# A change to a kernel

A Trainium2 kernel in raw Bass. Each change is traced through the code before it is run; then its result is given, and at the end why.

## The inputs

From the reference program:

~~~python
D_MODEL = 1024
BATCH = 1
SEQ = 256
DEPTH = 1
HEAD_DIM = D_MODEL // 8
DN_HEADS = 4
DN_DK = HEAD_DIM
DN_DV = HEAD_DIM
DN_CONV = 4
DN_CHUNK = 64
FOX_HEADS = 4
FOX_HD = HEAD_DIM
FOX_BLOCK = 128
MOE_EXPERTS = 32
MOE_TOPK = 4
MOE_FF = D_MODEL
MOE_BLOCK = 128
SWIGLU_LIMIT = 7.0
SWIGLU_ALPHA = 1.702
N_MOD = 6
RMS_EPS = 1e-6
L2_EPS = 1e-6
DN_QKV = DN_HEADS * (2 * DN_DK + DN_DV)
DN_W = DN_HEADS * DN_DV
FOX_W = FOX_HEADS * FOX_HD
IN_SIZES = (DN_QKV, DN_W, DN_HEADS, DN_HEADS, 3 * FOX_W, FOX_HEADS, D_MODEL, D_MODEL)
N_IN = sum(IN_SIZES)
kernel_name = "hybrid_deltanet_fox_moe_adaln"
_drawn_inputs = setup_inputs
def setup_inputs(seed: int = 0) -> dict:
    key = jax.random.key(seed)
    ks = jax.random.split(key, 24)
    f32 = jnp.float32
    nrm = jax.random.normal
    x = nrm(ks[0], (BATCH, SEQ, D_MODEL), f32)
    c = nrm(ks[1], (BATCH, D_MODEL), f32)
    w_ada = nrm(ks[2], (DEPTH, D_MODEL, N_MOD * D_MODEL), f32) * (0.5 * D_MODEL ** -0.5)
    b_ada = 0.02 * nrm(ks[3], (DEPTH, N_MOD * D_MODEL), f32)
    g_norm1 = 1.0 + 0.02 * nrm(ks[4], (DEPTH, D_MODEL), f32)
    w_in = nrm(ks[5], (DEPTH, D_MODEL, N_IN), f32) * D_MODEL ** -0.5
    conv_w = nrm(ks[6], (DEPTH, DN_CONV, DN_QKV), f32) * DN_CONV ** -0.5
    a_log = jnp.log(jax.random.uniform(ks[7], (DEPTH, DN_HEADS), f32, 1.0, 16.0))
    dt = jnp.exp(jax.random.uniform(ks[8], (DEPTH, DN_HEADS), f32, math.log(1e-3), math.log(1e-1)))
    dt_bias = jnp.log(jnp.expm1(dt))
    g_onorm = 1.0 + 0.02 * nrm(ks[9], (DEPTH, DN_DV), f32)
    b_fgate = jax.random.uniform(ks[10], (DEPTH, FOX_HEADS), f32, 1.0, 4.0)
    w_o_delta = nrm(ks[11], (DEPTH, DN_W, D_MODEL), f32) * DN_W ** -0.5
    w_o_fox = nrm(ks[12], (DEPTH, FOX_W, D_MODEL), f32) * FOX_W ** -0.5
    w_out = nrm(ks[13], (DEPTH, D_MODEL, D_MODEL), f32) * D_MODEL ** -0.5
    g_norm2 = 1.0 + 0.02 * nrm(ks[14], (DEPTH, D_MODEL), f32)
    w_router = nrm(ks[15], (DEPTH, D_MODEL, MOE_EXPERTS), f32) * D_MODEL ** -0.5
    b_router = 0.01 * nrm(ks[16], (DEPTH, MOE_EXPERTS), f32)
    w_gate_up = nrm(ks[17], (DEPTH, MOE_EXPERTS, D_MODEL, 2 * MOE_FF), f32) * D_MODEL ** -0.5
    b_gate_up = 0.01 * nrm(ks[18], (DEPTH, MOE_EXPERTS, 2 * MOE_FF), f32)
    w_down = nrm(ks[19], (DEPTH, MOE_EXPERTS, MOE_FF, D_MODEL), f32) * MOE_FF ** -0.5
    b_down = 0.01 * nrm(ks[20], (DEPTH, MOE_EXPERTS, D_MODEL), f32)
    g_final = 1.0 + 0.02 * nrm(ks[21], (D_MODEL,), f32)
    return {"x": x, "c": c, "w_ada": w_ada, "b_ada": b_ada, "g_norm1": g_norm1, "w_in": w_in,
            "conv_w": conv_w, "a_log": a_log, "dt_bias": dt_bias, "g_onorm": g_onorm, "b_fgate": b_fgate,
            "w_o_delta": w_o_delta, "w_o_fox": w_o_fox, "w_out": w_out, "g_norm2": g_norm2,
            "w_router": w_router, "b_router": b_router, "w_gate_up": w_gate_up, "b_gate_up": b_gate_up,
            "w_down": w_down, "b_down": b_down, "g_final": g_final}
def setup_inputs(seed=0):
    import zlib
    import numpy as np
    out = dict(_drawn_inputs(seed))
    spreads = {}
    factors = {'g_norm1': 2.874,
     'g_onorm': 4.882,
     'b_gate_up': 55.644,
     'b_down': 64.0,
     'g_final': 7.412,
     'g_norm2': 6.842,
     'b_router': 7.585}
    for name, (base, spread) in spreads.items():
        noise = np.random.default_rng([zlib.crc32(name.encode()), seed]).standard_normal(out[name].shape)
        drawn = base * np.exp(spread * noise) if base else spread * noise
        out[name] = __import__('jax').numpy.asarray(drawn.astype(out[name].dtype))
    for name, factor in factors.items():
        out[name] = (out[name] * factor).astype(out[name].dtype)
    return out
~~~

## The kernel

This version passes the check below. Parts that the changes do not touch are left out, as marked.

~~~python
from contextlib import ExitStack
import concourse.bass as bass
from concourse import mybir
F32 = mybir.dt.float32
U32 = mybir.dt.uint32
F32R = mybir.dt.float32r
ALU = mybir.AluOpType
ACT = mybir.ActivationFunctionType
AX = mybir.AxisListType
P = 128
BIG = 1e30
def mask_columns():
    kept = [("ident", P), ("iota_slot", 64), ("iota_expert", 32), ("rms_eps", 1), ("ones", P), ("before", P),
            ("bias_row", 64), ("fold", 32)]
    early = [("cum_chunk", P), ("suffix_chunk", P), ("cum_all_ones", 2 * P),
             ("outside_strict", P), ("outside_incl_t", P), ("fox_open", P), ("fox_outside", P)]
    early += [(f"level{s}", P) for s in range(6)]
    out = []
    for pack in (kept, early):
        at, d = 0, {}
        for name, w in pack:
            d[name] = (at, w)
# ... lines 23 to 25 left out
def layer_kernel(nc, x, c, w_ada, b_ada, g_norm1, w_in, conv_w, a_log, dt_bias, g_onorm, b_fgate,
                 w_o_delta, w_o_fox, w_out, g_norm2, w_router, b_router, w_gate_up, b_gate_up,
                 w_down, b_down, g_final, kept_masks, early_masks, out):
    T, D = x.shape[1], x.shape[2]
    KD = D // P
    TT = T // P
    HD = g_onorm.shape[1]
    H = a_log.shape[1]
    CH = 64
    NCH = T // CH
    E = w_router.shape[2]
    FF = w_down.shape[2]
    SLOTS = 64
    PAIRS = E // 2
    TOPK = 4
    SCALE = float(HD) ** -0.5
    LIMIT, ALPHA = 7.0, 1.702
    EPS = 1e-6
    UNIT = 2048
    NSTREAM = 8
    LEVELS = 6
    QKV = 3 * H * HD
    W = H * HD
    COL_Z = QKV
    COL_SMALL = COL_Z + W
    COL_FOX = COL_SMALL + 2 * H
    COL_F = COL_FOX + 3 * W
    COL_GATES = COL_F + H
    (KEPT, NKEPT), (EARLY, NEARLY) = mask_columns()
    with ExitStack() as ctx:
        ring_at = -(-nc.sbuf_base // 32) * 32
        ring = ctx.enter_context(nc.sbuf_tensor("ring", [P, 20, UNIT], F32))
        PERSIST = 12234 + 32 + 64 + 256 + 256 + 1024
        kept_at = -(-nc.sbuf_base // 32) * 32
        kept = ctx.enter_context(nc.sbuf_tensor("kept", [P, PERSIST], F32))
        assert kept_at == ring_at + 4 * 20 * UNIT
        assert nc.sbuf_base == kept_at + 4 * PERSIST
        bias_r = ctx.enter_context(nc.sbuf_tensor("bias_r", [P, 2, 512], F32R))
        sel_r = ctx.enter_context(nc.sbuf_tensor("sel_r", [P, 2, P], F32R))
        ps = ctx.enter_context(nc.psum_tensor("ps", [P, 8, 512], F32))
        def rounded(name, at, n):
            return nc.alloc_sbuf_tensor_at(name, [P, n], F32R, offset=at)[:, :]
        sems = {}
        def S(name):
            if name not in sems:
                sems[name] = ctx.enter_context(nc.semaphore(name))
            return sems[name]
        flat = ring[:, :, :].rearrange("p u n -> p (u n)")
        def arena(at, n):
            return flat[:, NSTREAM * UNIT + at:NSTREAM * UNIT + at + n]
        def keep(at, n):
            return kept[:, at:at + n]
        def arena_r(name, at, n):
            return rounded(name, ring_at + 4 * (NSTREAM * UNIT + at), n)
# ... lines 80 to 123 left out
        qkv = arena(8228, 3072).rearrange("p (m n) -> p m n", n=T)
        qn, kn, vT = qkv[:, 0:4, :], qkv[:, 4:8, :], qkv[:, 8:12, :]
        fqk = arena(11300, 2048).rearrange("p (m n) -> p m n", n=T)
        fv = arena(13348, 1024).rearrange("p (t n) -> p t n", t=TT)
        masks_early = arena(14372, NEARLY)
        gb = arena(16292, 2048).rearrange("p (t h n) -> p t h n", t=TT, h=2 * H)
        kbx = arena(18340, 1024).rearrange("p (t h n) -> p t h n", t=TT, h=H)
        vb = arena(19364, 1024).rearrange("p (t h n) -> p t h n", t=TT, h=H)
        kd = arena(20388, 1024).rearrange("p (t h n) -> p t h n", t=TT, h=H)
        attn_t = arena(21412, 1024).rearrange("p (t h n) -> p t h n", t=TT, h=H)
        tmp = arena(22436, 2048)
        Lm = arena(5120, 1024).rearrange("p (t h n) -> p t h n", t=TT, h=H)
        Mm = arena(6144, 1024).rearrange("p (t h n) -> p t h n", t=TT, h=H)
        Rm = arena(7168, 1024).rearrange("p (t h n) -> p t h n", t=TT, h=H)
        Xm = arena(16292, 1024).rearrange("p (t h n) -> p t h n", t=TT, h=H)
        Um = arena(17316, 1024).rearrange("p (t h n) -> p t h n", t=TT, h=H)
        dec_l = arena(22436, 1024).rearrange("p (t h n) -> p t h n", t=TT, h=H)
        dec_a = arena(23460, 1024).rearrange("p (t h n) -> p t h n", t=TT, h=H)
        u_sb = dec_l
        w_t = dec_a
        state = Lm[:, 0]
        vnew = Mm
        o_sb = Rm
        exg = keep(o + 1257, 1024).rearrange("p (h n) -> p h n", h=H)
        oaT = arena(12324, 1024).rearrange("p (h n) -> p h n", h=H)
        obT = arena(11300, 1024).rearrange("p (h n) -> p h n", h=H)
        def km(name):
            a, w = KEPT[name]
            return masks_kept[:, a:a + w]
        def em(name, w=None):
            a, w0 = EARLY[name]
            return masks_early[:, a:a + (w or w0)]
        ident = km("ident")
        _at = [0]
        def sm(n):
            _at[0] += n
            assert _at[0] <= 704
            return small[:, _at[0] - n:_at[0]]
# ... lines 162 to 192 left out
        BCVEC = {"c": 0, "b_ada": KD, "g1": 7 * KD, "g2": 8 * KD, "conv": 9 * KD, "go": 9 * KD + 48}
# ... lines 194 to 196 left out
        def vec(name, i=0, n=1):
            return vecs[:, BCVEC[name] + i:BCVEC[name] + i + n]
        def extra_rounds(eng, one_round):
            eng.wait_ge(S("rounds_ready"), 1)
            n = eng.value_load(rounds_u[0:1, 0:1], min_val=0, max_val=T // SLOTS - 1)
            with eng.If(n > 0):
                with eng.Fori(1, n + 1) as q:
                    one_round(q)
            return n
        def wait_past_first(eng, sem, count):
            if not (isinstance(count, int) and count == 0):
                eng.wait_ge(sem, count)
        def bank(b, a=0, n=512):
            return ps[:, b, a:a + n]
        win3 = w_in[0].rearrange("(k p) n -> p k n", p=P)
        def ada_unit(part, k):
            return w_ada[0, k * P:(k + 1) * P, part * UNIT:(part + 1) * UNIT], None
        def win_unit(col):
            return win3[:, :, col:col + 256], ("p (k n) -> p k n", dict(k=KD))
        def rows_unit(w, r0, kk):
            return (w[0, r0:r0 + kk * P, :].rearrange("(k p) n -> p k n", p=P), ("p (k n) -> p k n", dict(k=kk)))
        UNITS = [("ada0", k, ada_unit(0, k)) for k in range(KD)]
# ... lines 219 to 228 left out
        NUNITS = len(UNITS)
        UNIT_AT = {(name, i): n for n, (name, i, _) in enumerate(UNITS)}
        WHOLE = 1
        SPLIT = [("dn", u) for u in range(WHOLE, 6)] + [("fqk", u) for u in range(4)]
        SPLIT += [("fv", u) for u in range(2)] + [("z", u) for u in range(2)]
        BEFORE_GATES = len(SPLIT)
        SPLIT += [("gates", u) for u in range(6)]
        HI_BUF = [n % 2 for n in range(BEFORE_GATES)] + [0, 1, 1, 1, 2, 2]
        HI_PREV = [max([j for j in range(n) if HI_BUF[j] == b], default=None) for n, b in enumerate(HI_BUF)]
        hi_bufs = [arena_r(f"w_hi{b}", at, UNIT) for b, at in enumerate((0, UNIT, 22440))]
        def hi_buf_r(n):
            return hi_bufs[HI_BUF[n]].rearrange("p (k n) -> p k n", k=KD)
        def unit_sb(n):
            return ring[:, n % NSTREAM, :]
        lo_slots = [rounded(f"w_lo{k}", ring_at + 4 * UNIT * k, UNIT) for k in range(NSTREAM)]
        def unit_r(n):
            return lo_slots[n % NSTREAM]
        def unit_arrived(pe, name, i):
            n = UNIT_AT[(name, i)]
            pe.wait_ge(S(f"slot_in{n % NSTREAM}"), 16 * (n // NSTREAM + 1))
            return unit_sb(n)
        STREAMED = [16 * len(range(k, NUNITS, NSTREAM)) for k in range(NSTREAM)] + [0] * 12
        def expert_chunk_sem(u):
            return S(f"slot_in{u}")
        block = ctx.enter_context(nc.Block())
        @block.sync
        def _(sp):
            def stream(n):
                _, _, (src, view) = UNITS[n]
                if n >= NSTREAM:
                    sp.wait_ge(S("unit_used"), n - NSTREAM + 1)
                dst = unit_sb(n)
                if view:
                    dst = dst.rearrange(view[0], **view[1])
                sp.dma_start(dst, src).then_inc(S(f"slot_in{n % NSTREAM}"), 16)
# ... lines 264 to 281 left out
            def load_gu(e, par, u):
                src = w_gate_up[0, e, u * 2 * P:(u + 1) * 2 * P, :].rearrange("(p k) n -> p (k n)", k=2)
                s0 = par * KD + 2 * u
                sp.dma_start(flat[:, s0 * UNIT:(s0 + 2) * UNIT], src).then_inc(expert_chunk_sem(s0), 16)
            def load_dn(e, j):
                src = w_down[0, e, j * 4 * P:(j + 1) * 4 * P, :].rearrange("(p k) n -> p (k n)", k=4)
                s0 = 16 + 2 * j
                sp.dma_start(flat[:, s0 * UNIT:(s0 + 2) * UNIT], src).then_inc(expert_chunk_sem(s0), 16)
# ... lines 290 to 309 left out
            def next_gu(I, i, par, us=range(4)):
                for u in us:
                    sp.wait_ge(S("gu_used"), I * 16 + (par * KD - 16 + 2 * u + 2))
                    load_gu(i * 2 + par, par, u)
            def next_dn(I, i, par, js=range(2)):
                for j in js:
                    sp.wait_ge(S("dn_used"), I * 8 + (par * 4 - 4 + 2 * j + 2))
                    load_dn(i * 2 + par, j)
            def load_round(I0, first):
# ... lines 319 to 322 left out
                if first:
# ... lines 324 to 326 left out
                    next_dn(I0 + 1, 1, 0)
                with sp.Fori(2 if first else 1, PAIRS - 3) as i:
                    next_gu(I0 + i, i, 0)
                    next_dn(I0 + (i - 1), i - 1, 1)
# ... lines 331 to 344 left out
            def one_round(q):
                load_round(q * PAIRS, False)
# ... lines 347 to 350 left out
        def _(pe):
            def mm(dst, lhsT, rhs, start, stop):
                return pe.matmul(dst, lhsT, rhs, start=start, stop=stop, skip_group_check=True)
# ... lines 354 to 361 left out
            def ada(part, b, ks=range(KD)):
                for k in ks:
                    w = unit_arrived(pe, f"ada{part}", k)
                    for q in range(4):
                        last = mm(ps[32 * q:32 * q + 32, b, :], cb[:, k, :], w[:, 512 * q:512 * q + 512],
                                  k == 0, k == KD - 1)
                    last.then_inc(S("unit_used"), 1)
            def mod_transposes(part, b):
                pe.wait_ge(S("mod_rows_sb"), part + 1)
                if part == 1:
                    pe.wait_ge(S("run_in"), 64)
                    for k in range(2):
                        pe.transpose(bank(5, 256 + 16 * k, 12), run_rows[0:12, k:256:2], ident[0:12, 0:12])
                for s in range(4):
                    last = pe.transpose(bank(b, s * P, P), mod_rows[:, s * P:(s + 1) * P], ident)
                if part > 0:
                    rows = slice(64, P) if part == 1 else slice(0, 64)
                    runs = mod_rows.rearrange("p (u n k) -> p u k n", u=2, k=2)
                    for j in range(4):
                        last = pe.transpose(bank(5, j * 64, 64), runs[rows, j // 2, j % 2, :], ident[rows, rows])
                last.then_inc(S("mod_cols_ps"), 1)
            pe.wait_ge(S("cb_ready"), 1)
            ada(0, 4, range(2))
            pe.wait_ge(S("xsq_ready"), 1)
            for k in range(KD):
                last = mm(bank(5, 0, T), km("ones"), tmp.rearrange("p (k n) -> p k n", k=KD)[:, k, :],
                          k == 0, k == KD - 1)
            last.then_inc(S("xss_ps"), 1)
            ada(0, 4, range(2, KD))
            mod_transposes(0, 6)
            nproj = [0]
            def three_passes(dst, stat, mov, k):
                for i, (a, b) in enumerate(((0, 0), (0, 1), (1, 0))):
                    last = mm(dst, stat[a], mov[b], k == 0 and i == 0, k == KD - 1 and i == 2)
                return last
            def bank_free(n):
                if 1 < n < 8:
                    pe.wait_ge(S("conv_ready"), n - 1)
                elif n >= 8:
                    pe.wait_ge(S("proj_taken"), n - 7)
            def project_split(name, u, ms):
                n = nproj[0]
                b = n % 2
                ns = n - WHOLE
                lo = unit_r(UNIT_AT[(name, u)]).rearrange("p (k n) -> p k n", k=KD)
                if ns == 0:
                    pe.wait_ge(S("hT_split"), 1)
                hi = hi_buf_r(ns)
                if ms[0] == 0:
                    bank_free(n)
                for m in ms:
                    cols = slice(m * P, (m + 1) * P)
                    pe.wait_ge(S("split_lo"), 2 * ns + (2 if name == "fv" else m + 1))
                    for k in range(KD):
                        if name == "fv":
                            last = three_passes(bank(b, m * T, T), (hT_hi_r[:, k, cols], hT_lo_r[:, k, cols]),
                                                (hi[:, k, :], lo[:, k, :]), k)
                        else:
                            last = three_passes(bank(b, m * T, T), (hi[:, k, cols], lo[:, k, cols]),
                                                (hT_hi_r[:, k, :], hT_lo_r[:, k, :]), k)
                    if m == 0:
                        last.then_inc(S("half_used"), 1)
                return last
            def project(name, u, ms=(0, 1)):
                n = nproj[0]
                b = n % 2
                if (name, u) in SPLIT:
                    last = project_split(name, u, ms)
                    if ms[-1] == 1:
                        last.then_inc(S("unit_used"), 1)
                        nproj[0] += 1
                    return
                w = unit_arrived(pe, name, u).rearrange("p (k n) -> p k n", k=KD)
                if ms[0] == 0 and n >= 2:
                    bank_free(n)
                for m in ms:
                    for k in range(KD):
                        if n == 0 and m == 0 and k % 4 == 0:
                            pe.wait_ge(S("hT_low" if k == 0 else "hT_high"), 1)
                        lhsT, rhs = w[:, k, m * P:(m + 1) * P], (hT_first if n < WHOLE else hT)[:, k, :]
                        last = mm(bank(b, m * T, T), lhsT, rhs, k == 0, k == KD - 1)
                if ms[-1] == 1:
                    last.then_inc(S("unit_used"), 1)
                    nproj[0] += 1
# ... lines 446 to 448 left out
            for k in range(KD):
                last = three_passes(ps[0:12, 2, 0:T], (wsmall_hi_r[:, k, :], wsmall_lo_r[:, k, :]),
                                    (hT_hi_r[:, k, :], hT_lo_r[:, k, :]), k)
            last.then_inc(S("small_ps"), 1)
# ... lines 453 to 475 left out
            last.then_inc(S("cums_ps"), 1)
            for half in range(2):
                pe.wait_ge(S("qk_sq_ready"), half + 1)
                if half == 0:
                    pe.wait_ge(S("cums_taken"), 1)
                else:
                    pe.wait_ge(S("rowF_taken"), 1)
                for h in range(H):
                    last = mm(bank((2, 7, 5, 6)[2 * half + h // 2], (h % 2) * T, T), km("ones"),
                              tmp[:, half * 1024 + h * T:half * 1024 + (h + 1) * T], True, True)
                last.then_inc(S("qk_ss_ps"), 1)
                if half == 0:
                    project("fqk", 3)
            project("fv", 0)
            project("fv", 1)
            pe.wait_ge(S("unit_qk"), 2)
            pe.wait_ge(S("qk_ss_taken"), 1)
            for t in range(TT):
                for h in range(H):
                    last = pe.transpose(bank((2, 7)[t], h * P, P), kn[:, h, t * P:(t + 1) * P], ident)
            last.then_inc(S("tok_ps"), 1)
            pe.wait_ge(S("dec_ready"), 1)
            pe.wait_ge(S("exg_ready"), 1)
            for t in range(TT):
                for h in range(H):
                    last = pe.transpose(bank(3 + t, h * P, P), vT[:, h, t * P:(t + 1) * P], ident)
            last.then_inc(S("tok_ps"), 1)
            project("z", 0)
            project("z", 1)
            pe.wait_ge(S("tok_taken"), 1)
            for t in range(TT):
                for h in range(H):
                    a = kn[:, h, t * P:(t + 1) * P]
                    last = mm(bank((2, 7)[t], h * P, P), a, a, True, True)
            last.then_inc(S("pairs_ps"), 1)
            pe.wait_ge(S("tok_taken"), 2)
            pe.wait_ge(S("unit_qk"), 1)
            for t in range(TT):
                for h in range(H):
                    last = mm(bank(3 + t, h * P, P), kn[:, h, t * P:(t + 1) * P], qn[:, h, t * P:(t + 1) * P],
                              True, True)
            last.then_inc(S("pairs_ps"), 1)
            pe.wait_ge(S("rowF_taken"), 1)
            ada(1, 5)
            mod_transposes(1, 6)
            pe.wait_ge(S("X1_ready"), 1)
            for t in range(TT):
                for h in range(H):
                    last = pe.transpose(bank((2, 7)[t], h * P, P), Xm[:, t, h, :], ident)
            last.then_inc(S("U1_ps"), 1)
            project("gates", 0)
            pe.wait_ge(S("mod_cols_taken"), 2)
            pe.wait_ge(S("attn_ready"), 1)
            for s in range(1, LEVELS):
                pe.wait_ge(S("U_ready"), s)
                pe.wait_ge(S("M_ready"), s)
                if s in (2, 3):
                    pe.wait_ge(S("fox_s_taken"), s - 1)
                if s == 5:
                    pe.wait_ge(S("fox_pt_ready"), 1)
                for t in range(TT):
                    for h in range(H):
                        last = mm(bank((2, 7)[t], h * P, P), Mm[:, t, h, :], Um[:, t, h, :], True, True)
                last.then_inc(S("R_ps"), 1)
                project("gates", s, (0,))
                pe.wait_ge(S("R_ready"), s)
                if s > 1:
                    pe.wait_ge(S("X_ready"), s - 1)
                for t in range(TT):
                    for h in range(H):
                        last = mm(bank(5 + t, h * P, P), Xm[:, t, h, :], Rm[:, t, h, :], True, True)
                last.then_inc(S("XR_ps"), 1)
                if s < LEVELS - 1:
                    for t in range(TT):
                        for h in range(H):
                            last = mm(bank(3 + t, h * P, P), Rm[:, t, h, :], Xm[:, t, h, :], True, True)
                    last.then_inc(S("RX_ps"), 1)
                if s == 1:
                    for h in range(H):
                        last = mm(bank((2, 7)[h // 2], (h % 2) * T, T), fqk[:, h, P:T], fqk[:, H + h, :], True, True)
                    last.then_inc(S("fox_ps"), 1)
                if s == 2:
                    for h in range(H):
                        last = mm(bank(2, h * P, P), fqk[:, h, 0:P], fqk[:, H + h, 0:P], True, True)
                    last.then_inc(S("fox_ps"), 1)
                if s == 4:
                    pe.wait_ge(S("fox_p_ready"), 1)
                    for h in range(H):
                        pe.transpose(bank((2, 7)[h // 2], (h % 2) * T, P), fox_p0[:, h, :], ident)
                        last = pe.transpose(bank((2, 7)[h // 2], (h % 2) * T + P, P), fox_p1[:, h, 0:P], ident)
                    last.then_inc(S("fox_ps"), 1)
                if s == 5:
                    for h in range(H):
                        last = pe.transpose(bank(2, h * P, P), fox_p1[:, h, P:T], ident)
                    last.then_inc(S("fox_ps"), 1)
                project("gates", s, (1,))
            pe.wait_ge(S("U_ready"), LEVELS)
            pe.wait_ge(S("fox_pt_ready"), 2)
            for t in range(TT):
                for h in range(H):
                    last = mm(bank((2, 7)[t], h * P, P), Um[:, t, h, :], vb[:, t, h, :], True, True)
            last.then_inc(S("uw_ps"), 1)
            for t in range(TT):
                for h in range(H):
                    last = mm(bank(3 + t, h * P, P), kbx[:, t, h, :], Um[:, t, h, :], True, True)
            last.then_inc(S("uw_ps"), 1)
            for h in range(H):
                b = 5 + h // 2
                mm(bank(b, (h % 2) * T, T), fv[:, 0, h * P:(h + 1) * P], fox_pt0[:, h, :], True, False)
                last = mm(bank(b, (h % 2) * T + P, P), fv[:, 1, h * P:(h + 1) * P], fox_pt1[:, h, :], False, True)
            last.then_inc(S("fox_ps"), 1)
            pe.wait_ge(S("uw_taken"), 1)
            pe.wait_ge(S("uw_taken"), 2)
            pe.wait_ge(S("qd_ready"), 1)
            pe.wait_ge(S("hT_whole"), 1)
            between_state = {1: lambda: project("gates", LEVELS, (1,)), 2: lambda: project("gates", LEVELS + 1, (1,)),
                             3: lambda: ada(2, 6, range(3, 6))}
            between_vnew = {0: lambda: project("gates", LEVELS, (0,)), 1: lambda: project("gates", LEVELS + 1, (0,)),
                            2: lambda: ada(2, 6, range(3)), 3: lambda: ada(2, 6, range(6, KD))}
            for n in range(NCH):
                t, r = n // 2, (n % 2) * CH
                rows = slice(r, r + CH)
                toks = slice(n * CH, (n + 1) * CH)
                if n > 0:
                    pe.wait_ge(S("state_ready"), n)
                    for h in range(H):
                        last = mm(ps[rows, 2, h * P:(h + 1) * P], w_t[:, t, h, rows], state[:, h, :], True, True)
                    last.then_inc(S("ws_ps"), 1)
                    for h in range(H):
                        mm(ps[rows, 3 + t, h * P:(h + 1) * P], qn[:, h, toks], state[:, h, :], h == 0, False)
                    between_state[n]()
                pe.wait_ge(S("vnew_ready"), n + 1)
                if n < NCH - 1:
                    for h in range(H):
                        last = mm(bank(7, h * P, P), kd[rows, t, h, :], vnew[rows, t, h, :], True, True)
                    last.then_inc(S("ds_ps"), 1)
                if n == 0:
                    for h in range(H):
                        mm(ps[rows, 3, h * P:(h + 1) * P], attn_t[rows, t, h, rows], vnew[rows, t, h, :], h == 0, True)
                elif n % 2:
                    cols = rows if n == 1 else slice(0, P)
                    for h in range(H):
                        last = mm(ps[cols, 3 + t, h * P:(h + 1) * P], attn_t[:, t, h, cols], vnew[:, t, h, :],
                                  False, True)
                    last.then_inc(S("o_ps"), 1)
# ... lines 621 to 624 left out
            def out_branch(w, o, b, g, sem):
                for m in (2 * g, 2 * g + 1):
                    for k in range(H):
                        last = mm(bank(b, (m % 2) * T, T), w[k // 2][:, k % 2, m * P:(m + 1) * P], o[:, k, :],
                                  k == 0, k == H - 1)
                last.then_inc(S(sem), 1)
# ... lines 631 to 653 left out
            def token_sums(g):
                for m in (2 * g, 2 * g + 1):
                    pe.wait_ge(S("x1_ready"), m + 1)
                    for t in range(TT):
                        last = mm(bank(2 * t + m // 4, (m % 4) * P, P), xT[:, m, t * P:(t + 1) * P], ident,
                                  m % 4 == 0, False)
                if g % 2 == 1:
                    last.then_inc(S("x1_summed"), 1)
            def raw_logits(half):
                for j in range(4):
                    last = mm(ps[32 * j:32 * j + 32, 5, 0:T], wrout[:, 4 * half + j, :], xT[:, 4 * half + j, :],
                              half == 0, half == 1)
                if half == 1:
                    last.then_inc(S("logits_ps"), 1)
# ... lines 668 to 695 left out
            def open_sums():
                pe.wait_ge(S("gate_w_ready"), 1)
                for t in range(TT):
                    last = pe.transpose(ps[0:E, 7, t * P:(t + 1) * P], gate_w[:, t, :], ident)
                last.then_inc(S("route_ps"), 1)
                pe.wait_ge(S("bdown_ready"), 1)
                for t in range(TT):
                    for d in range(2):
                        mm(bank(2 * t + d), scat[:, t * P:(t + 1) * P], ypair[:, d * 512:(d + 1) * 512],
                           False, False)
            def gather(n):
                pe.wait_ge(S("onehot_ready"), n)
                for half in range(2):
                    b = 7 - half
                    for kk in range(4):
                        k = 4 * half + kk
                        for t in range(TT):
                            last = mm(bank(b, kk * P, P), h2tok[:, t, k * P:(k + 1) * P], onehot[:, t, :],
                                      t == 0, t == TT - 1)
                    last.then_inc(S("xg_ps"), 1)
            def gate_up_bias(i, par):
                e = i * 2 + par
                pe.wait_ge(S("sel_ready"), e + 1)
                wait_past_first(pe, S("gate_ready"), e)
                wait_past_first(pe, S("up_ready"), e)
                for b in range(2):
                    mm(bank(4 + b), sel_r[:, par, :], bias_r[:, b, :], True, False)
            def gate_up(i, par, first=False):
                for k in range(KD):
                    if first and k == 4:
                        pe.wait_ge(S("xg_high_ready"), i + 1)
                    if k % 2 == 0:
                        pe.wait_ge(expert_chunk_sem(par * KD + k), i * 16 + (16 + STREAMED[par * KD + k]))
                    for q in range(4):
                        last = mm(ps[64 * (q % 2):64 * (q % 2) + 64, 4 + q // 2, :], xg[:, k, par * 64:par * 64 + 64],
                                  ring[:, par * KD + k, 512 * q:512 * q + 512], False, k == KD - 1)
                    last.then_inc(S("gu_used"), 1)
            def act_transposes(i, par):
                pe.wait_ge(S("act_ready"), i * 2 + (par + 1))
                fours = gate_a.rearrange("s (p k) -> s k p", k=4)
                for kk in range(4):
                    last = pe.transpose(bank(7, kk * P, P), fours[:, kk, :], ident)
                last.then_inc(S("act_t_ps"), 1)
            def down(i, par, early=False):
                e = i * 2 + par
                pe.wait_ge(S("act_t_ready"), e + 1)
                for k in range(KD):
# ... lines 743 to 749 left out
                    for d in range(2):
                        at = kk * 1024 + d * 512
                        last = mm(ps[64 * d:64 * d + 64, 6, :], lhsT, unit[:, at:at + 512], k == 0, k == KD - 1)
                    if k % 2 == 1:
                        last.then_inc(S("dn_used"), 1)
            def scat_transposes():
                for t in range(TT):
                    last = pe.transpose(bank(7, t * P, P), gated[:, t, :], ident)
                last.then_inc(S("scat_ps"), 1)
            def scatter():
                for t in range(TT):
                    for d in range(2):
                        last = mm(bank(2 * t + d), scat[:, t * P:(t + 1) * P], ypair[:, d * 512:(d + 1) * 512],
                                  False, False)
                last.then_inc(S("scattered"), 1)
            def last_scatter(I0):
                pe.wait_ge(S("scat_ready"), I0 + PAIRS)
                for d in range(2):
                    pe.wait_ge(S("y_moved"), I0 * 4 + (4 * PAIRS - 1 + d))
                    for t in range(TT):
                        last = mm(bank(2 * t + d), scat[:, t * P:(t + 1) * P], ypair[:, d * 512:(d + 1) * 512],
                                  False, True)
                        if t + d == 1:
                            last.then_inc(S("half_summed"), 1)
                last.then_inc(S("scattered"), 1)
# ... lines 775 to 802 left out
            def one_round(q):
                I0 = q * PAIRS
                gather(I0 + 1)
                pe.wait_ge(S("slots_taken"), 1)
                gate_up_bias(I0, 0)
                pe.wait_ge(S("xg_ready"), I0 + 1)
                pair(I0, True, True, opening=isinstance(q, int))
                with pe.Fori(1, PAIRS - 1) as i:
                    pair(I0 + i, False, True)
                pair(I0 + (PAIRS - 1), False, False)
                last_scatter(I0)
# ... lines 814 to 816 left out
        def _(act):
            chain = [0]
            def link(ins):
                chain[0] += 1
                ins.then_inc(S("act_chain"), 1)
                act.wait_ge(S("act_chain"), chain[0])
            A = act.activation
# ... lines 824 to 831 left out
            act.wait_ge(S("x_t"), 4)
            link(A(xTf[:, 1024:2048].rearrange("p (b n) -> p b n", b=2), ps[:, 2:4, :], ACT.Copy))
            act.wait_ge(S("xT_half"), 1)
            act.wait_ge(S("vecs_t"), 1)
# ... lines 836 to 839 left out
            def split_hi(n, m):
                name, u = SPLIT[n]
                w = unit_arrived(act, name, u).rearrange("p (k n) -> p k n", k=KD)
                cols = slice(m * P, (m + 1) * P)
                prev = HI_PREV[n]
                if HI_BUF[n] == 2 and prev is None:
                    act.wait_ge(S("attn_ready"), 1)
                elif prev is not None:
                    if m == 0 and name != "fv" and SPLIT[prev][0] != "fv":
                        act.wait_ge(S("half_used"), prev + 1)
                    else:
                        act.wait_ge(S("unit_used"), UNIT_AT[SPLIT[prev]] + 1)
                A(hi_buf_r(n)[:, :, cols], w[:, :, cols], ACT.Copy).then_inc(S("split_hi"), 1)
# ... lines 853 to 865 left out
            def take(name, u):
# ... lines 867 to 877 left out
                if name == "fv":
                    dst = fv[:, :, 256 * u:256 * u + 256]
                else:
                    dst = {"fqk": fqk, "z": zT, "gates": gates}[name][:, 2 * u:2 * u + 2, :]
                A(dst, src, f).then_inc(S("proj_taken"), 1)
            def silu_qkv(u):
                act.wait_ge(S("conv_ready"), u + 1)
                return A(qkv[:, 2 * u:2 * u + 2, :], qkv[:, 2 * u:2 * u + 2, :], ACT.Silu)
            for u in range(6):
                take("dn", u)
            act.wait_ge(S("small_ps"), 1)
            A(small_t[0:12, :], ps[0:12, 2, 0:T], ACT.Copy).then_inc(S("small_t_ready"), 1)
            for u in range(3):
                silu_qkv(u)
# ... lines 892 to 908 left out
            act.wait_ge(S("cums_ps"), 2)
            link(A(exg.rearrange("p (b h) n -> p b (h n)", b=2), ps[:, 3:5, :], ACT.Exp))
            A(eg, exg[:, :, CH - 1:T:CH], ACT.Copy).then_inc(S("exg_ready"), 1)
            take("fqk", 3)
            act.wait_ge(S("qk_ss_ps"), 2)
# ... lines 914 to 934 left out
            for s in range(1, LEVELS):
                act.wait_ge(S("R_ps"), s)
                A(Rm[:, 0], bank(2).rearrange("p (h n) -> p h n", h=H), ACT.Copy)
                A(Rm[:, 1], bank(7).rearrange("p (h n) -> p h n", h=H), ACT.Copy).then_inc(S("R_ready"), 1)
                if s < LEVELS - 1:
                    split_hi(BEFORE_GATES + s + 1, 0)
# ... lines 941 to 947 left out
                if s == 4:
                    act.wait_ge(S("fox_ps"), 3)
                    A(fox_pt0[:, 0:2, :], ps[:, 2, :].rearrange("p (h n) -> p h n", h=2), ACT.Copy)
                    A(fox_pt0[:, 2:4, :], ps[:, 7, :].rearrange("p (h n) -> p h n", h=2), ACT.Copy).then_inc(
                        S("fox_pt_ready"), 1)
                if s == 5:
# ... lines 954 to 958 left out
            act.wait_ge(S("uw_ps"), 1)
            A(u_sb[CH:P, 0], ps[CH:P, 2, :].rearrange("p (h n) -> p h n", h=H), ACT.Copy)
            A(u_sb[:, 1], bank(7).rearrange("p (h n) -> p h n", h=H), ACT.Copy).then_inc(S("uw_taken"), 1)
            act.wait_ge(S("uw_ps"), 2)
            A(w_t, ps[:, 3:5, :].rearrange("p t (h n) -> p t h n", h=H), ACT.Copy).then_inc(S("uw_taken"), 1)
            act.wait_ge(S("fox_ps"), 5)
            A(obT, ps[:, 5:7, :].rearrange("p b (h n) -> p (b h) n", h=2), ACT.Copy).then_inc(S("obT_ready"), 1)
            take("gates", LEVELS)
            take("gates", LEVELS + 1)
# ... lines 968 to 981 left out
            def runs_of(a):
                return a.rearrange("s (u p k) -> s u p k", u=2, k=2)
            def take_h2tok(t, b):
                dst = h2tok[:, t, 512 * b:512 * b + 512].rearrange("s (u k p) -> s u p k", u=2, k=2)
                return A(dst, runs_of(bank(2 * t + b)), ACT.Copy)
# ... lines 987 to 1005 left out
            act.wait_ge(S("gt2_ps"), 1)
            A(gt2_row.rearrange("p (b n) -> p b n", b=2), ps[:, 6:8, :], ACT.Copy).then_inc(S("gt2_taken"), 1)
            act.wait_ge(S("top_ready"), 1)
            for t in range(TT):
# ... lines 1010 to 1012 left out
            def take_xg(n):
                act.wait_ge(S("xg_ps"), n)
                for k in range(4):
                    last = A(xg[:, k, :], bank(7, k * P, P), ACT.Identity, scale=A2_runs[:, k:k + 1],
                             bias=B2_runs[:, k:k + 1])
                last.then_inc(S("xg_ready"), 1)
            def expert(i, par, more):
                e = i * 2 + par
                act.wait_ge(S("gate_ready"), e + 1)
                A(sig_a, gate_a, ACT.Sigmoid, scale=ALPHA).then_inc(S("sig_ready"), 1)
                if par == 1 and more:
                    take_xg(i * 2 + 3)
                act.wait_ge(S("act_t_ps"), e + 1)
                A(act_t, bank(7), ACT.Copy).then_inc(S("act_t_ready"), 1)
            def one_round(q):
                I0 = q * PAIRS
                take_xg(I0 * 2 + 1)
                for par in range(2):
                    expert(I0, par, True)
                with act.Fori(1, PAIRS - 1) as i:
                    for par in range(2):
                        expert(I0 + i, par, True)
                for par in range(2):
                    expert(I0 + (PAIRS - 1), par, False)
# ... lines 1037 to 1039 left out
            def square(t, d):
                return A(x2sq[:, t, 512 * d:512 * d + 512], bank(2 * t + d), ACT.Square,
                         accum_out=x1_ss[:, t, d:d + 1])
# ... lines 1043 to 1046 left out
            for t in range(TT):
                if t == 0:
                    act.wait_ge(S("half_summed"), nr * 2 + 2)
                else:
                    act.wait_ge(S("scattered"), nr * PAIRS + PAIRS)
                link(square(t, 1))
# ... lines 1053 to 1055 left out
            for t in range(TT):
                for d in range(2):
                    cols = slice(512 * d, 512 * d + 512)
                    act.wait_ge(S("out_sb"), 2 * t + d + 1)
                    act.dma_start(out[0, t * P:(t + 1) * P, cols], x2[:, t, cols]).then_inc(S("out_done"), 16)
            act.wait_ge(S("out_done"), 32 * TT)
        @block.vector
        def _(dve):
            chain = [0]
            def link(ins):
                chain[0] += 1
                ins.then_inc(S("dve_chain"), 1)
                dve.wait_ge(S("dve_chain"), chain[0])
# ... lines 1069 to 1073 left out
            dve.wait_ge(S("x_t"), 2)
            CP(xTf[:, 0:1024].rearrange("p (b n) -> p b n", b=2), ps[:, 0:2, :]).then_inc(S("xT_half"), 1)
            dve.wait_ge(S("xsq_ready"), 1)
            dve.wait_ge(S("rstd_ready"), 1)
# ... lines 1078 to 1094 left out
            def take_mod_rows(part, b):
                dve.wait_ge(S("unit_used"), UNIT_AT[(f"ada{part}", KD - 1)] + 1)
                CP(mod_rows, bank(b)).then_inc(S("mod_rows_sb"), 1)
# ... lines 1098 to 1110 left out
            for u in range(6):
                dve.wait_ge(S("unit_used"), UNIT_AT[("dn", u)] + 1)
                for back in range(4):
                    for m in (2 * u, 2 * u + 1):
                        w = vec("conv", 12 * (3 - back) + m)
                        drawn = bank(u % 2, (m % 2) * T, T - back)
                        if back == 0:
                            last = TS(qkv[:, m, :], drawn, w, None, ALU.mult)
                        else:
                            last = STT(qkv[:, m, back:T], drawn, w, qkv[:, m, back:T], ALU.mult, ALU.add)
                    if back < 3:
# ... lines 1122 to 1161 left out
            for half in range(2):
# ... lines 1163 to 1165 left out
                if half == 0:
                    STT(v, v, SCALE, r, ALU.mult, ALU.mult).then_inc(S("unit_qk"), 1)
                else:
                    TTn(v, v, r, ALU.mult).then_inc(S("unit_qk"), 1)
            dve.wait_ge(S("unit_qk"), 2)
# ... lines 1171 to 1182 left out
            def per_head(dst, b, f):
                return TTn(dst, bank(b).rearrange("p (h n) -> p h n", h=H), f.unsqueeze(2).to_broadcast([P, H, P]),
                           ALU.mult)
# ... lines 1186 to 1193 left out
            last.then_inc(S("tok_taken"), 1)
            dve.wait_ge(S("pairs_ps"), 1)
            dve.wait_ge(S("decay_ready"), 1)
            for t in range(TT):
# ... lines 1198 to 1201 left out
            def level(s):
                for t in range(TT):
                    last = TTn(Mm[:, t], Lm[:, t], em(f"level{s}").unsqueeze(1).to_broadcast([P, H, P]), ALU.mult)
                return last
# ... lines 1206 to 1210 left out
            level(1).then_inc(S("M_ready"), 1)
            dve.wait_ge(S("pairs_ps"), 2)
            for t in range(TT):
                last = TTn(attn_t[:, t], bank(3 + t).rearrange("p (h n) -> p h n", h=H), dec_a[:, t], ALU.mult)
            last.then_inc(S("attn_ready"), 1)
            TTn(qn, qn, exg, ALU.mult).then_inc(S("qd_ready"), 1)
            take_mod_rows(1, 5)
            take_mod(1, 6)
            dve.wait_ge(S("U1_ps"), 1)
            CP(Um[:, 0], bank(2).rearrange("p (h n) -> p h n", h=H))
            CP(Um[:, 1], bank(7).rearrange("p (h n) -> p h n", h=H)).then_inc(S("U_ready"), 1)
            for s in range(1, LEVELS):
                if s < LEVELS - 1:
                    dve.wait_ge(S("R_ps"), s)
                    level(s + 1).then_inc(S("M_ready"), 1)
                dve.wait_ge(S("XR_ps"), s)
                TTn(Um, Um, ps[:, 5:7, :].rearrange("p t (h n) -> p t h n", h=H), ALU.subtract).then_inc(
                    S("U_ready"), 1)
                if s < LEVELS - 1:
                    dve.wait_ge(S("RX_ps"), s)
                    TTn(Xm, Xm, ps[:, 3:5, :].rearrange("p t (h n) -> p t h n", h=H), ALU.subtract).then_inc(
                        S("X_ready"), 1)
                    dve.wait_ge(S("X_ready"), s)
# ... lines 1234 to 1255 left out
            dve.wait_ge(S("uw_ps"), 1)
            CP(vnew[0:CH, 0], ps[0:CH, 2, :].rearrange("p (h n) -> p h n", h=H)).then_inc(S("vnew_ready"), 1)
            dve.wait_ge(S("uw_taken"), 1)
            for n in range(NCH):
# ... lines 1260 to 1276 left out
            def take_yb(g):
                dve.wait_ge(S("yb_ps"), g + 1)
                gb_ms = gates[:, 8 + 2 * g:10 + 2 * g, :]
                TTn(gb_ms, bank(g % 2).rearrange("p (m n) -> p m n", m=2), gb_ms, ALU.mult).then_inc(S("yb_taken"), 1)
# ... lines 1281 to 1364 left out
            def build(dst, i, weigh):
                for par in range(2):
                    for t in range(TT):
                        col = i * 2 + par
                        d = dst[:, t, par * SLOTS:(par + 1) * SLOTS]
                        if weigh:
                            last = TS(d, km("iota_slot"), posm[:, t, bass.ds(col, 1)], gate_w[:, t, bass.ds(col, 1)],
                                      ALU.is_equal, ALU.mult)
                        else:
                            last = TS(d, km("iota_slot"), posm[:, t, bass.ds(col, 1)], x1_rstd[:, t:t + 1],
                                      ALU.is_equal, ALU.mult)
                return last
            def select(e, par):
                rows = km("bias_row").rearrange("p (h e) -> p h e", h=2)[:, :, bass.ds(e, 1)]
                return CP(sel_r[:, par, :].rearrange("p (h c) -> p h c", h=2), rows.to_broadcast([P, 2, SLOTS]))
            def take_xg(n):
                dve.wait_ge(S("xg_ps"), n)
                for k in range(4, KD):
                    last = TS(xg[:, k, :], bank(6, (k - 4) * P, P), A2_runs[:, k:k + 1], B2_runs[:, k:k + 1],
                              ALU.mult, ALU.add)
                last.then_inc(S("xg_high_ready"), 1)
# ... lines 1386 to 1435 left out
            def later_round(q):
                dve.wait_ge(S("scattered"), q * PAIRS)
                TS(posm, posm, -float(SLOTS), None, ALU.add).then_inc(S("posm_moved"), 1)
                dve.wait_ge(S("posm_moved"), q)
                one_round(q)
# ... lines 1441 to 1476 left out
_INS = ["x", "c", "w_ada", "b_ada", "g_norm1", "w_in", "conv_w", "a_log", "dt_bias", "g_onorm", "b_fgate",
# ... lines 1478 to 1483 left out
    same = (r // 64) == (q // 64)
# ... lines 1485 to 1498 left out
        for name, (at, w) in d.items():
# ... lines 1500 to 1502 left out
def kernel(**inputs):
# ... lines 1504 to 1511 left out
    for name, value in values:
        a = _np.ascontiguousarray(value)
        arrays[f"in_{name}_dram"] = a
        args.append(nc.dram_tensor(f"in_{name}_dram", a.shape, _mybir.dt.from_np(a.dtype), kind="ExternalInput").ap())
    shape = inputs["x"].shape
    args.append(nc.dram_tensor("out_0_dram", shape, _mybir.dt.float32, kind="ExternalOutput").ap())
# ... lines 1518 to 1521 left out
~~~

## The check

Each version is built for the chip and then run in the instruction-level simulator with its race detector on. The run must end, and the outputs must be finite and agree with the reference within bounds. A version can fail by a data race, a semaphore race, a deadlock, NaN or inf, wrong values, a read of memory that it has not written, or a refusal by the build. The simulator fills memory that was never written with NaN and refuses most reads of bytes that still belong to an earlier tile.

## Change 1, to the kernel above

~~~diff
--- before.py
+++ after.py
@@ -389,6 +389,23 @@
             last.then_inc(S("xss_ps"), 1)
             ada(0, 4, range(2, KD))
             mod_transposes(0, 6)
+            def chunk_products(banks, a, b):
+                for t in range(TT):
+                    for h in range(H):
+                        for r in range(2):
+                            rows = slice(r * CH, r * CH + CH)
+                            last = mm(ps[rows, banks[t], h * P + r * CH:h * P + r * CH + CH], a[rows, t, h, rows],
+                                      b[rows, t, h, rows], True, True)
+                return last
+            def chunk_pairs(banks, a, b):
+                for t in range(TT):
+                    for h in range(H):
+                        for r in range(2):
+                            rows = slice(r * CH, r * CH + CH)
+                            toks = slice(t * P + r * CH, t * P + r * CH + CH)
+                            last = mm(ps[rows, banks[t], h * P + r * CH:h * P + r * CH + CH], a[:, h, toks],
+                                      b[:, h, toks], True, True)
+                return last
             nproj = [0]
             def three_passes(dst, stat, mov, k):
                 for i, (a, b) in enumerate(((0, 0), (0, 1), (1, 0))):
@@ -503,18 +520,10 @@
             project("z", 0)
             project("z", 1)
             pe.wait_ge(S("tok_taken"), 1)
-            for t in range(TT):
-                for h in range(H):
-                    a = kn[:, h, t * P:(t + 1) * P]
-                    last = mm(bank((2, 7)[t], h * P, P), a, a, True, True)
-            last.then_inc(S("pairs_ps"), 1)
+            chunk_pairs((2, 7), kn, kn).then_inc(S("pairs_ps"), 1)
             pe.wait_ge(S("tok_taken"), 2)
             pe.wait_ge(S("unit_qk"), 1)
-            for t in range(TT):
-                for h in range(H):
-                    last = mm(bank(3 + t, h * P, P), kn[:, h, t * P:(t + 1) * P], qn[:, h, t * P:(t + 1) * P],
-                              True, True)
-            last.then_inc(S("pairs_ps"), 1)
+            chunk_pairs((3, 4), kn, qn).then_inc(S("pairs_ps"), 1)
             pe.wait_ge(S("rowF_taken"), 1)
             ada(1, 5)
             mod_transposes(1, 6)
@@ -533,23 +542,14 @@
                     pe.wait_ge(S("fox_s_taken"), s - 1)
                 if s == 5:
                     pe.wait_ge(S("fox_pt_ready"), 1)
-                for t in range(TT):
-                    for h in range(H):
-                        last = mm(bank((2, 7)[t], h * P, P), Mm[:, t, h, :], Um[:, t, h, :], True, True)
-                last.then_inc(S("R_ps"), 1)
+                chunk_products((2, 7), Mm, Um).then_inc(S("R_ps"), 1)
                 project("gates", s, (0,))
                 pe.wait_ge(S("R_ready"), s)
                 if s > 1:
                     pe.wait_ge(S("X_ready"), s - 1)
-                for t in range(TT):
-                    for h in range(H):
-                        last = mm(bank(5 + t, h * P, P), Xm[:, t, h, :], Rm[:, t, h, :], True, True)
-                last.then_inc(S("XR_ps"), 1)
+                chunk_products((5, 6), Xm, Rm).then_inc(S("XR_ps"), 1)
                 if s < LEVELS - 1:
-                    for t in range(TT):
-                        for h in range(H):
-                            last = mm(bank(3 + t, h * P, P), Rm[:, t, h, :], Xm[:, t, h, :], True, True)
-                    last.then_inc(S("RX_ps"), 1)
+                    chunk_products((3, 4), Rm, Xm).then_inc(S("RX_ps"), 1)
                 if s == 1:
                     for h in range(H):
                         last = mm(bank((2, 7)[h // 2], (h % 2) * T, T), fqk[:, h, P:T], fqk[:, H + h, :], True, True)
@@ -573,11 +573,17 @@
             pe.wait_ge(S("fox_pt_ready"), 2)
             for t in range(TT):
                 for h in range(H):
-                    last = mm(bank((2, 7)[t], h * P, P), Um[:, t, h, :], vb[:, t, h, :], True, True)
+                    for r in range(2):
+                        rows = slice(r * CH, r * CH + CH)
+                        last = mm(ps[rows, (2, 7)[t], h * P:(h + 1) * P], Um[rows, t, h, rows], vb[rows, t, h, :],
+                                  True, True)
             last.then_inc(S("uw_ps"), 1)
             for t in range(TT):
                 for h in range(H):
-                    last = mm(bank(3 + t, h * P, P), kbx[:, t, h, :], Um[:, t, h, :], True, True)
+                    for r in range(2):
+                        rows = slice(r * CH, r * CH + CH)
+                        last = mm(bank(3 + t, h * P + r * CH, CH), kbx[rows, t, h, :], Um[rows, t, h, rows],
+                                  r == 0, r == 1)
             last.then_inc(S("uw_ps"), 1)
             for h in range(H):
                 b = 5 + h // 2
~~~

### Trace

1. Hunks, in order.
   - `chunk_products` writes the 64x64 blocks (r,r) of each head, from SBUF rows `rows`, to `ps[rows, banks[t], ...]`. `chunk_pairs` does the same with all 128 partitions contracted.
   - The pair products go to banks 2,7 (kn·kn) and 3,4 (kn·qn), each with one `pairs_ps` increment.
   - In the levels, `R_ps` covers banks 2,7, `XR_ps` banks 5,6 and `RX_ps` banks 3,4. All three are now diagonal only.
   - The u product goes to banks 2,7 per row half. The w product goes to banks 3,4 with output on all 128 partitions, contraction over 64 rows, and flags `r == 0, r == 1`. Each has one `uw_ps` increment.

2. Semaphores. Each replaced loop incremented on its last matmul, and each helper returns its last matmul for the same `.then_inc`. `pairs_ps` still ends at 2, `R_ps` and `XR_ps` at 5, `RX_ps` at 4, and `uw_ps` at 2. Every `pe.wait_ge` survives in place. The Trainium skill's TensorE page says matmuls complete in program order, so one increment on the last product covers the others. No count changes.

3. Block indices of `chunk_pairs`. With t=0, h=0, r=0: tokens 0:64, output `ps[0:64, 2, 0:64]`. With t=0, h=2, r=1: tokens 64:128, output `ps[64:128, 2, 320:384]`. With t=1, h=3, r=1: tokens 192:256, output `ps[64:128, 7, 448:512]`. M and N are 64, K is 128, and the output starts at partition 0 or 64. These are legal column tiles, and the last column is 511.

4. What do the unwritten off-diagonal blocks hold? DVE still reads whole banks 3+t into `attn_t[:, t]`. Before the pairs, banks 2,7 held transposes of `kn` and banks 3,4 held transposes of `vT`. Both are fully written and finite. The old full products also had nonzero cross-chunk entries, so `dec_a` had to zero them, and likewise the decay for `Lm`. A finite stale value times zero is still zero. The mask contents are left out, but the old algorithm needed the same zeros. `attn_t[:, t, h, cols]` at odd n, which contracts all 128 rows, therefore still sees zeros across chunks.

5. Level s=1. Banks 2,7 hold the full transposes of `Xm`, copied to `Um`. `chunk_products((2, 7), Mm, Um)` then overwrites the diagonal blocks. `Rm` is copied whole, and its off-diagonal blocks come from the transposes. `Um` subtracts `ps[:, 5:7, :]` whole. Bank 5 was filled by `ada(1, 5)` and partly by run transposes, and bank 6 by `mod_transposes(1, 6)`, so the off-diagonal blocks of `Um` become finite rubbish. `Xm` likewise subtracts stale `vT` values from banks 3,4.

6. Does that rubbish reach a result? At s=2, banks 2,7 off the diagonal hold the fox scores written at s=1, and `Rm` takes them. At s=5 they hold the transposed fox probabilities. Every matmul reader of `Mm`, `Um`, `Xm` or `Rm` in the loop takes `[rows, t, h, rows]`, which is diagonal only. The u product reads `Um[rows, t, h, rows]`, and so does the w product. The single full transpose of `Xm` precedes the loop. Each level only adds or subtracts a bounded stale value, so no overflow arises. The rubbish stays unread by anything that matters, and NaN has no source here.

7. Arithmetic. All these matrices are block diagonal by 64-token chunk, so (M^T U) on block (r,r) needs only rows r, and the same holds for XR and RX. For u, rows r need `Um[rows,..,rows]` against `vb[rows]`, with output rows r by 128 columns, so both halves fill banks 2,7. For w, columns r need only `kbx[rows]`, so `bank(3 + t, h*P + r*CH, 64)` is complete on 128 partitions.

8. Accumulate flags of w. For h=0, r=0 starts, clearing the bits of bank 3 on all four quadrants, and writes columns 0:64. Then r=1 writes columns 64:128 without a start. Its bits are clear, so it overwrites. For h=1, r=0 clears again and r=1 overwrites 192:256. At h=3 the columns are 384:448 and 448:512. Cleared bits leave data intact, so the values are right if the writes land undisturbed.

9. Row tiles in `chunk_products`. With r=0, operands lie at partitions 0:64 and output at partitions 0:64, in quadrants 0 and 1. With r=1, operands lie at 64:128 and output in quadrants 2 and 3. Neighbours come from different row tiles into one bank, but never into one quadrant. The PSUM page reports the measured collision for one bank and one quadrant, although the vendor wording it quotes speaks of the whole bank. On the measured rule this closes. The u product has the same placement.

10. Row tiles in the w product. With t=0, h=0, r=0: `kbx[0:64, 0, 0, :]` is stationary in row tile 0, M=128, output on partitions 0:128 of bank 3. The next instruction, r=1, has `kbx[64:128, 0, 0, :]` in row tile 64, with output again on partitions 0:128 of bank 3. All four quadrants are shared and each has 64 fp32 columns. No wait or full-array matmul stands between them. Disjoint columns do not help, since the collision goes by bank and quadrant. The Trainium skill says different row tiles run concurrently, and that two TensorE writes from different row tiles of one tiling mode into one bank and quadrant raise a collision at 4 columns or more. In-order completion does not separate the streaming phases. The pattern repeats between r=1 of one head and r=0 of the next, 16 matmuls over banks 3 and 4.

11. Does the earlier code already do this back to back? In `mod_transposes(1, 6)`, `run_rows[0:12]` and `runs[64:128]` both reach bank 5, but four full-row transposes of `mod_rows` stand between them. In the state loop, `kd[rows, ...]` alternates halves of bank 7 across n, with `state_ready` waits between. The printed lines of the passing code show no adjacent case, so nothing there settles the w product favourably.

12. Cross-engine access to banks 3,4. The w product follows the `U_ready` wait at 6 and the level waits on X, so DVE has finished its reads of banks 3,4. Banks 2,7 are guarded by `fox_pt_ready` at 2. No new cross-engine overlap appears.

13. Weighing. Values, counts and stale blocks all hold. The one open fault is the w product, where adjacent matmuls from row tiles 0 and 64 write the same bank and quadrants with nothing between them. If the race detector models row-tile collisions, it stops there first. If it treats the TensorE queue as ordered, the version passes. The forecast is a PSUM bank conflict, with considerable doubt about whether the check models it.

Verdict before the run: it fails with a data race (chance of passing: 46 in 100).

### Result

The version failed with a data race.

~~~text
PsumBankConflict: PSUM bank conflict (core 0): PE WRITE(ps) and the earlier PE WRITE(ps) both use PSUM bank 3, partitions 0-31, and nothing orders them: the earlier instruction is PE instruction #1405 and engine PE is only synchronized with PE instructions through #1364. PSUM collision: two Tensor Engine matmuls from different row tiles (stationary operands at SBUF partitions 0 and 64, tiling mode 64x128) write the same PSUM bank quadrant (partitions 0-127 and 0-127) without ordering. The PE array runs different row tiles of one tiling mode concurrently; on trn2 this is NRT error 1004 (PSUM_COLLISION) at 4 or more fp32 columns per matmul and silently wrong sums at 1-2 columns.
Prior Instruction I-2298 :  PE Matmult out=[dt.float32@ps_set+1536:[[4096, 128], [1, 64]]] in=[dt.float32@ring_set+33700:[[40960, 64], [1, 64]], dt.float32@ring_set+34724:[[40960, 64], [1, 128]]] start_tensor_calc=True stop_tensor_calc=False tile_size=(64, 128) tile_position=(0, 0) 
Current Instruction I-2299 :  PE Matmult out=[dt.float32@ps_set+1600:[[4096, 128], [1, 64]]] in=[dt.float32@ring_set+2655204:[[40960, 64], [1, 64]], dt.float32@ring_set+2656164:[[40960, 64], [1, 128]]] start_tensor_calc=False stop_tensor_calc=True tile_size=(64, 128) tile_position=(64, 0) 
~~~

## Trying a fix

Step 10 found it: I-2298 reads `kbx[0:64]` and I-2299 `kbx[64:128]`, both writing partitions 0-127 of bank 3. PE is synchronized only through #1364, before #1405. The repair orders row tile 0's writes before row tile 64's without contracting stale `Um` blocks.

~~~diff
--- before.py
+++ after.py
@@ -579,10 +579,13 @@
                                   True, True)
             last.then_inc(S("uw_ps"), 1)
-            for t in range(TT):
-                for h in range(H):
-                    for r in range(2):
-                        rows = slice(r * CH, r * CH + CH)
+            for r in range(2):
+                rows = slice(r * CH, r * CH + CH)
+                for t in range(TT):
+                    for h in range(H):
                         last = mm(bank(3 + t, h * P + r * CH, CH), kbx[rows, t, h, :], Um[rows, t, h, rows],
-                                  r == 0, r == 1)
+                                  True, True)
+                if r == 0:
+                    last.then_inc(S("w_half_ps"), 1)
+                    pe.wait_ge(S("w_half_ps"), 1)
             last.then_inc(S("uw_ps"), 1)
             for h in range(H):
~~~

The eight products of row tile 0 finish before `w_half_ps` releases the eight of row tile 64, and within each half the row tile is constant. Every product is complete, so starting each one clears bits but keeps earlier data, and `uw_ps` still ends at 2. One semaphore is added to a total not fully printed. A later collision or a value fault could still have been hidden, but the placements printed after it are unchanged and separated by waits. Chance of passing: 86 in 100.

The patched version passed the check.

The run confirms that one wait between the halves is enough for the check; the patched version was not run on a chip. The patch cures the fault and keeps every chunked product of the change. It gives up the overlap of the two row tiles in the w product. The forecast's "separated by waits" is false of the next lines: the fox products follow with no wait, on banks 5 and 6, all 128 rows contracted. No other printed place needs mending.

## Why change 1 failed

The deciding rule is in the Trainium skill's PSUM page: TensorE writes from different row tiles of one tiling mode into one bank and quadrant need ordering, even at disjoint columns. Before the change these lines were protected by full-height operands, since each product contracted all 128 rows and so never changed row tile. A chip would be harmed: at 64 columns per matmul the skill reports error 1004.

The trace in hindsight. The forecast of the trace was right, and step 10 decided it. Its 16 matmuls recount as 2·4·2. One clause of step 11 is false: `kd[rows, ...]` does not alternate halves of bank 7. It writes `bank(7, h * P, P)` on all 128 partitions at each n where it is issued, and what alternates is the row tile, so the `state_ready` waits that the step names matter there. The result settles step 13's doubt about whether the check models row tiles. It also supports step 9: the chunked levels and the u product, which change row tile but write different quadrants, were issued earlier without a report, and the patched version passed with them in place. Step 4 rested on mask contents that are left out; the pass agrees with it.

To carry over. When a contraction over 128 partitions is split into two 64-row matmuls, check the output partitions as well as the columns. If both halves write the same PSUM bank and quadrants with nothing to order the first half's writes before the second's, they can collide, whereas halves in different quadrants do not.
